# A change to a kernel

A Trainium2 kernel in Tile. Each change is traced through the code before it is run; then its result is given, and at the end why.

## The inputs

From the reference program:

~~~python
D_MODEL = 1024
BATCH = 1
SEQ = 256
DEPTH = 1
D_MIX = D_MODEL
NSA_HEADS = 8
NSA_KV_GROUPS = 2
NSA_HEAD_DIM = 64
NSA_HPG = NSA_HEADS // NSA_KV_GROUPS
CMP_BLOCK = 32
CMP_STRIDE = 16
CMP_HIDDEN = 256
SLC_BLOCK = 64
SLC_TOPK = 8
WINDOW = 512
FORCE_SCORE = 1e4
GLA_HEADS = 4
GLA_DK = 64
GLA_DV = 128
GLA_GATE_RANK = 16
GLA_TAU = 16.0
GLA_CHUNK = 64
ROPE_THETA = 500000.0
ROT_DIM = NSA_HEAD_DIM // 4
D_FF = 2816
CONV_W = 3
EPS = 1e-6
Q_BLOCK = 64
NEG = -1e30
NSA_Q_W = NSA_HEADS * NSA_HEAD_DIM
NSA_KV_W = NSA_KV_GROUPS * NSA_HEAD_DIM
GLA_QK_W = GLA_HEADS * GLA_DK
GLA_V_W = GLA_HEADS * GLA_DV
IN_SPLITS = [NSA_Q_W, 6 * NSA_KV_W, 3 * NSA_HEADS, GLA_QK_W, GLA_QK_W, GLA_V_W, GLA_GATE_RANK, GLA_V_W]
D_IN = sum(IN_SPLITS)
GRID_W = 64
D_CONV = 1024
CONV_WIDTH = 3
N_HEADS = 8
N_KV_HEADS = 2
HEAD_DIM = 128
AXIS_DIM = HEAD_DIM // 2
ROPE_THETA_2 = 10000.0
Q_BLOCK_2 = 128
D_Q = N_HEADS * HEAD_DIM
D_KV = N_KV_HEADS * HEAD_DIM
N_GROUPS = 8
EXPERTS_PER_GROUP = 8
def setup_inputs(seed=0):
    out = dict(first_inputs(seed))
    for name, value in second_inputs(seed + 1).items():
        if name != "x":
            out[name + "_2"] = value
    return out
def setup_inputs(seed=0):
    import zlib
    import numpy as np
    out = dict(_drawn_inputs(seed))
    spreads = {}
    factors = {'nsa_q_norm': 3.837,
     'nsa_k_norm': 4.188,
     'cmp_pos_k': 5.382,
     'norm1_g_2': 2.675,
     'q_norm_g_2': 8.0,
     'k_norm_g_2': 8.0,
     'norm2_g_2': 3.097}
    for name, (base, spread) in spreads.items():
        noise = np.random.default_rng([zlib.crc32(name.encode()), seed]).standard_normal(out[name].shape)
        drawn = base * np.exp(spread * noise) if base else spread * noise
        out[name] = __import__('jax').numpy.asarray(drawn.astype(out[name].dtype))
    for name, factor in factors.items():
        out[name] = (out[name] * factor).astype(out[name].dtype)
    return out
~~~

## The kernel

This version passes the check below. Parts that the changes do not touch are left out, as marked.

~~~python
from contextlib import ExitStack
import numpy as np
import concourse.bass as bass
import concourse.tile as tile
from concourse import mybir
from concourse._compat import with_exitstack
F32 = mybir.dt.float32
F32R = mybir.dt.float32r
BF = mybir.dt.bfloat16
I32 = mybir.dt.int32
AF = mybir.ActivationFunctionType
OP = mybir.AluOpType
AX = mybir.AxisListType
S, D = 256, 1024
EPS = 1e-6
NEG = -1e30
DFF = 2816
NE, DE = 64, 512
SLOTS = 32
RSQRT_MAGIC = float(0x5F3759DF)
def _consts():
    f = np.float32
# ... lines 23 to 33 left out
    def rope(t):
        a = (t.astype(f)[..., None] * inv).astype(f)
        cs, sn = np.cos(a).astype(f), np.sin(a).astype(f)
        return np.concatenate([cs, cs], -1), np.concatenate([-sn, sn], -1)
# ... lines 38 to 55 left out
CST, CLAY = _consts()
# ... lines 57 to 61 left out
PCOLS = _o
# ... lines 63 to 66 left out
RCOLS = _o
def _pack(inp):
    col = lambda a: np.asarray(a).reshape(-1, 128).T
    pe = lambda a: np.asarray(a)[0].reshape(16, 2, 64).transpose(1, 2, 0).reshape(128, 16)
    cw = np.asarray(inp["conv_w"])[0].reshape(3, 44, 128).transpose(2, 1, 0).reshape(128, 132)
    cw2 = np.asarray(inp["conv_w_2"])[0].reshape(3, 8, 128).transpose(2, 1, 0).reshape(128, 24)
    par = np.concatenate([col(inp["attn_norm"]), col(inp["ffn_norm"]), col(inp["norm1_g_2"]), col(inp["norm2_g_2"]),
                          cw, col(inp["conv_b"]), cw2, pe(inp["cmp_pos_k"]), pe(inp["cmp_pos_v"])], 1)
    r = lambda a: np.asarray(a).reshape(-1)
    row = np.concatenate([r(inp["nsa_q_norm"]), r(inp["nsa_k_norm"]), r(inp["gla_out_norm"]), r(inp["q_norm_g_2"]),
                          r(inp["k_norm_g_2"]), r(inp["norm2_g_2"])])[None]
    wg2 = np.concatenate([np.asarray(inp["gla_w_gate2"])[0], np.asarray(inp["gla_b_gate"])], 0)
    return np.ascontiguousarray(par), np.ascontiguousarray(row), np.ascontiguousarray(wg2)
@with_exitstack
def block_kernel(ctx: ExitStack, tc: tile.TileContext, A, out, dbg=None, stop=None):
    nc = tc.nc
    dbg = dbg or {}
    consts = ctx.enter_context(tc.tile_pool(name="consts", bufs=1))
    res = ctx.enter_context(tc.tile_pool(name="res", bufs=1))
    NR = 4
    ring = ctx.enter_context(tc.tile_pool(name="ring", bufs=NR))
    def dump(name, t):
        if name in dbg:
            nc.sync.dma_start(dbg[name], t)
    def load_raw(w, c0, n, name, k0=0, nk=8):
        t = ring.tile([128, nk, n], F32, name=name, tag="w")
        nc.sync.dma_start(t, w[k0 * 128:(k0 + nk) * 128, c0:c0 + n].rearrange("(k p) n -> p k n", p=128))
        return t
    dense = ExitStack()
    hla = dense.enter_context(tc.tile_pool(name="hla", bufs=4))
    xpool = dense.enter_context(tc.tile_pool(name="xpool", bufs=1))
    hlp = [[(hla, 4)], 0]
    def split(src, name, pool=None):
        sh = list(src.shape)
        if pool is None:
# ... lines 102 to 107 left out
            hi = pool.tile(sh, F32R, name=name + "h", tag="hi")
            lo = pool.tile(sh, F32R, name=name + "l", tag="lo")
        else:
            hi = pool.tile(sh, F32R, name=name + "h")
            lo = pool.tile(sh, F32R, name=name + "l")
        nc.scalar.activation(hi, src, AF.Copy)
        nc.vector.tensor_sub(lo, src, hi.bitcast(F32))
        return hi, lo
    def load_k(w, c0, n, name, k0=0, nk=8):
        out_, per = [], 1024 // n
        for k in range(k0, k0 + nk, 2 * per):
            raw = load_raw(w, c0, n, name, k, 2 * per)
            out_ += [(k + j * per, split(raw[:, j * per:(j + 1) * per], name)) for j in range(2)]
        return out_
    def load_c(w, c0, n, name):
        out_ = []
        for c in range(c0, c0 + n, 256):
            raw = load_raw(w, c, 256, name)
            out_ += [split(raw[:, :, j * 128:(j + 1) * 128], name) for j in range(2)]
        return out_
    xres = res.tile([128, 2, D], F32, name="xres")
    h1 = res.tile([128, 2, D], F32, name="h1")
    ident = consts.tile([128, 128], F32, name="ident")
    nc.scalar.dma_start(ident, A["ident"])
    par = consts.tile([128, PCOLS], F32, name="par")
# ... lines 133 to 135 left out
    cst = consts.tile([128, CST.shape[1]], F32, name="cst")
    def cc(k):
        o, n = CLAY[k]
        return cst[:, o:o + n]
    def pp(k):
        o, n = PLAY[k]
        return par[:, o:o + n]
    def rr(k):
        o, n = RLAY[k]
        return row[:, o:o + n]
    identb = consts.tile([128, 128], BF, name="identb")
    negb = consts.tile([128, 128], BF, name="negb")
    cmpb = consts.tile([128, 2, 16], BF, name="cmpb")
    beforeb = consts.tile([128, 128], BF, name="beforeb")
    onesb = consts.tile([128, 128], BF, name="onesb")
    def rsqrt_mean(ss, n, width, name):
        p = ss.shape[0]
        v = small.tile([p, n], F32, name=name + "v")
        nc.vector.tensor_scalar(v, ss, 1.0 / width, EPS, op0=OP.mult, op1=OP.add)
        y = small.tile([p, n], F32, name=name + "y")
        t = small.tile([p, n], F32, name=name + "t")
# ... lines 157 to 162 left out
        return y
    def copy(i, o, a, scale=None):
        if i % 2:
            nc.scalar.activation(o, a, AF.Copy, scale=1.0 if scale is None else scale)
        elif scale is None:
            nc.vector.tensor_copy(o, a)
        else:
            nc.vector.tensor_scalar(o, a, scale, None, op0=OP.mult)
    def gained_T(src, gain, pt_of, xp=None, half=None):
        hi, lo = xp or (xpool.tile([128, 8, S], F32R, name="xh"), xpool.tile([128, 8, S], F32R, name="xl"))
        for k2 in range(4) if half is None else (2 * half, 2 * half + 1):
            pt = pt_of()
            for k in range(2):
# ... lines 176 to 178 left out
            for k in range(2):
                kt = 2 * k2 + k
                p = pt[:, k * 256:k * 256 + 256]
                nc.scalar.activation(hi[:, kt], p, AF.Copy, scale=gain[:, kt:kt + 1])
                nc.vector.scalar_tensor_tensor(lo[:, kt], p, gain[:, kt:kt + 1], hi[:, kt].bitcast(F32),
                                               op0=OP.mult, op1=OP.subtract)
        return hi, lo
    def rstd_of(src, junk, name):
        sh = small.tile([128, 2, 2], F32, name=name + "sh")
        ss = small.tile([128, 2], F32, name=name + "ss")
        for h in range(2):
            for t in range(2):
                s = slice(h * 512, (h + 1) * 512)
                nc.scalar.activation(junk[:, s], src[:, t, s], AF.Square, accum_out=sh[:, h, t:t + 1])
        nc.vector.tensor_add(ss, sh[:, 0], sh[:, 1])
        return rsqrt_mean(ss, 2, D, name)
    def row_of(col, pool, pt_of, name):
        p = pt_of()
        for t in range(2):
            nc.tensor.matmul(p[:, t * 128:(t + 1) * 128], col[:, t:t + 1].to_broadcast([128, 128]), ident, start=True, stop=True)
        r = pool.tile([128, S], F32, name=name)
        nc.vector.tensor_copy(r, p[:, :S])
        return r
    def tokmm(o, xp, t, pieces, first=True, last=True):
        for j, (k0, wp) in enumerate(pieces):
            nk = wp[0].shape[1]
            n = 0
            for a, b in ((0, 0), (1, 0), (0, 1)):
                for k in range(nk):
                    nc.tensor.matmul(o, xp[a][:, k0 + k, t * 128:(t + 1) * 128], wp[b][:, k], start=(first and j == 0 and n == 0),
                                     stop=(last and j == len(pieces) - 1 and n == 3 * nk - 1))
                    n += 1
    def featmm(o, wp, xp, nk=8):
        n = 0
        for a, b in ((0, 0), (1, 0), (0, 1)):
            for k in range(nk):
                nc.tensor.matmul(o, wp[b][:, k], xp[a][:, k], start=(n == 0), stop=(n == 3 * nk - 1))
                n += 1
    TILE = dict(reuse_waits="tile")
    HL1 = 2
    w_in = A["w_in"]
    m1 = ExitStack()
    late = m1.enter_context(tc.tile_pool(name="late", bufs=1))
    small = m1.enter_context(tc.tile_pool(name="small1", bufs=2))
    mix = m1.enter_context(tc.tile_pool(name="mix", bufs=1))
    hlb = m1.enter_context(tc.tile_pool(name="hl1", bufs=HL1))
    hlp[0] = [(hla, 4), (hlb, HL1)]
    psum = m1.enter_context(tc.tile_pool(name="psum1", bufs=1, space=bass.MemoryType.PSUM))
    def pf(name="pf"):
        return psum.tile([128, 512], F32, name=name, tag="f", bufs=3)
    def pc_(name="pc"):
        return psum.tile([128, 512], F32, name=name, tag="c", bufs=2)
    def pt_(name="pt"):
        return psum.tile([128, 512], F32, name=name, tag="t", bufs=2)
    def po_(name="po"):
        return psum.tile([128, 512], F32, name=name, tag="o", bufs=1)
    xp = gained_T(xres, pp("attn_norm"), pf)
    cT = mix.tile([128, 2, S], F32, name="cT", tag="eT", bufs=2)
    pcv = pf()
    for i in range(2):
        raw = ring.tile([128, 8, 128], F32, name="w_cmp", tag="w")
        nc.sync.dma_start(raw, w_in[:, 512 + 128 * i:640 + 128 * i].rearrange("(k p) n -> p k n", p=128))
        featmm(pcv[:, i * 256:(i + 1) * 256], split(raw, "w_cmp"), xp)
    rstd = rstd_of(xres, h1[:, 1], "n1")
    row = mix.tile([128, 640], F32, name="row")
    nc.scalar.dma_start(row, A["row"][:, :640].to_broadcast([128, 640]))
    w_gg = mix.tile([128, 8, 48], F32, name="w_gg")
    nc.gpsimd.memset(w_gg, 0.0)
    nc.scalar.dma_start(w_gg[:, :, 0:24], w_in[:, 1280:1304].rearrange("(k p) n -> p k n", p=128))
    nc.scalar.dma_start(w_gg[:, :, 32:48], w_in[:, 2328:2344].rearrange("(k p) n -> p k n", p=128))
    wg2 = mix.tile([17, 256], F32, name="wg2")
    nc.scalar.dma_start(wg2, A["wg2"])
    w2c = mix.tile([128, 2, 2, 64], F32, name="w2c")
    nc.scalar.dma_start(w2c[:, 0], A["cmp_w2_k"].rearrange("(k p) n -> p k n", p=128))
    nc.scalar.dma_start(w2c[:, 1], A["cmp_w2_v"].rearrange("(k p) n -> p k n", p=128))
    qg = late.tile([128, 2, 8, 64], F32, name="qg", tag="qg_og")
    qsq = h1[:, 0].rearrange("p (t h d) -> p t h d", t=2, h=8)
    kg = mix.tile([128, 2, 4, 64], F32, name="kg", tag="kg_kdk")
    ksqq = mix.tile([128, 2, 4, 64], F32, name="ksqq", tag="ksqq_la")
    vv = mix.tile([128, 2, 4, 64], F32, name="vv")
    gt = mix.tile([128, 2, 8, 3], F32, name="gt")
    pqs = [pf(), pf()]
    wq = load_k(w_in, 0, 512, "w_q")
    nc.sync.dma_start(cst, A["cst"])
    nc.gpsimd.tensor_copy(identb, ident)
    nc.gpsimd.tensor_copy(negb, cc("negm"))
    nc.gpsimd.tensor_copy(cmpb, cc("cmpm").rearrange("p (t n) -> p t n", t=2))
    nc.gpsimd.tensor_copy(beforeb, cc("before"))
    nc.gpsimd.memset(onesb, 1.0)
    for pc in wq:
        for t in range(2):
            tokmm(pqs[t], xp, t, [pc], first=(pc[0] == 0), last=(pc[0] == 6))
    rrow = row_of(rstd, mix, pc_, "rrow1")
    rr2 = rrow[:, None, :].to_broadcast([128, 2, S])
    nc.vector.tensor_mul(cT, pcv.rearrange("p (i t) -> p i t", i=2), rr2)
    for t in range(2):
        pq = pqs[t]
        pq8 = pq.rearrange("p (h d) -> p h d", h=8)
        nc.scalar.activation(qsq[:, t], pq8, AF.Square, scale=rstd[:, t:t + 1])
        nc.vector.scalar_tensor_tensor(qg[:, t], pq8, rstd[:, t:t + 1], rr("qg")[:, None, :].to_broadcast([128, 8, 64]),
                                       op0=OP.mult, op1=OP.mult)
    pks = [pf(), pf()]
    for pc in load_k(w_in, 768, 512, "w_kv"):
        for t in range(2):
            tokmm(pks[t], xp, t, [pc], first=(pc[0] == 0), last=(pc[0] == 6))
    ggp = split(w_gg, "w_gg", pool=mix)
    for t in range(2):
        pk = pks[t]
        pk4 = pk.rearrange("p (b c g d) -> p b c g d", b=2, c=2, g=2)
        nc.scalar.activation(ksqq[:, t].rearrange("p (b g) d -> p b g d", b=2), pk4[:, :, 0], AF.Square, scale=rstd[:, t:t + 1])
        for b in range(2):
            nc.vector.scalar_tensor_tensor(kg[:, t, 2 * b:2 * b + 2], pk4[:, b, 0], rstd[:, t:t + 1],
                                           rr("kg")[:, 64 + 64 * b:128 + 64 * b][:, None, :].to_broadcast([128, 2, 64]),
                                           op0=OP.mult, op1=OP.mult)
        nc.scalar.activation(vv[:, t].rearrange("p (b g) d -> p b g d", b=2), pk4[:, :, 1], AF.Copy, scale=rstd[:, t:t + 1])
    pg = pc_()
    featmm(pg[:48, :S], ggp, xp)
    gl = mix.tile([17, S], F32, name="gl")
    nc.gpsimd.memset(gl, 1.0)
    nc.vector.tensor_mul(gl[:16], pg[32:48, :S], rrow[32:48])
    gr = mix.tile([128, S], F32, name="gr", tag="gr_pcT")
# ... lines 300 to 303 left out
        nc.tensor.transpose(pt[:, t * 128:(t + 1) * 128], gr[:, t * 128:(t + 1) * 128], ident)
    nc.scalar.activation(gt.rearrange("p t h c -> p t (h c)"), pt[:, :256].rearrange("p (t c) -> p t c", t=2)[:, :, :24],
                         AF.Tanh, scale=0.5)
    nc.vector.tensor_scalar(gt, gt, 0.5, 0.5, op0=OP.mult, op1=OP.add)
    nc.vector.tensor_mul(gt[:, :, :, 0], gt[:, :, :, 0], cc("cmpok")[:, :, None].to_broadcast([128, 2, 8]))
    qt = mix.tile([128, 2, S], F32, name="qt")
    kt_ = mix.tile([128, 2, S], F32, name="kt_")
    for i, dst in enumerate((qt, kt_)):
        pq = pf()
        for f, wp in enumerate(load_c(w_in, 1304 + 256 * i, 256, "w_gqk")):
            featmm(pq[:, f * 256:(f + 1) * 256], wp, xp)
        copy(i, dst.rearrange("p f t -> p (f t)"), pq)
    def rope1(x, nh, name):
        a = small.tile([128, 2, nh, 16], F32, name=name + "a", bufs=1)
        b = small.tile([128, 2, nh, 16], F32, name=name + "b", bufs=1)
        co = cc("ropec").rearrange("p (t d) -> p t d", t=2)
        si = cc("ropes").rearrange("p (t d) -> p t d", t=2)
        nc.vector.tensor_mul(a, x[:, :, :, 0:16], co[:, :, None, :].to_broadcast([128, 2, nh, 16]))
        nc.vector.tensor_mul(b[:, :, :, 0:8], x[:, :, :, 8:16], si[:, :, None, 0:8].to_broadcast([128, 2, nh, 8]))
        nc.vector.tensor_mul(b[:, :, :, 8:16], x[:, :, :, 0:8], si[:, :, None, 8:16].to_broadcast([128, 2, nh, 8]))
        nc.vector.tensor_add(x[:, :, :, 0:16], a, b)
    qss = small.tile([128, 16], F32, name="qss")
    nc.vector.tensor_reduce(qss, qsq.rearrange("p t h d -> p (t h) d"), axis=AX.X, op=OP.add)
    qrs = rsqrt_mean(qss, 16, 64, "qr")
    kss = small.tile([128, 8], F32, name="kss2")
    nc.vector.tensor_reduce(kss, ksqq.rearrange("p t h d -> p (t h) d"), axis=AX.X, op=OP.add)
    krs = rsqrt_mean(kss, 8, 64, "kr")
    qg3 = qg.rearrange("p t h d -> p (t h) d")
    nc.vector.tensor_mul(qg3, qg3, qrs[:, :, None].to_broadcast([128, 16, 64]))
    kg3 = kg.rearrange("p t h d -> p (t h) d")
    nc.vector.tensor_mul(kg3, kg3, krs[:, :, None].to_broadcast([128, 8, 64]))
    rope1(qg, 8, "rq")
    rope1(kg, 4, "rk")
    kd = h1[:, 1].rearrange("p (t h u d) -> p t h u d", t=2, h=4, u=2)
    for t in range(2):
        nc.scalar.activation(kd[:, t], kg[:, t][:, :, None, :].to_broadcast([128, 4, 2, 64]), AF.Copy)
    qT = mix.tile([128, 4, S], F32, name="qT")
    kT = mix.tile([128, 4, S], F32, name="kT")
    for t in range(2):
        pt = pt_()
        for p in range(4):
            nc.tensor.transpose(pt[:, p * 128:(p + 1) * 128], qg[:, t, 2 * p:2 * p + 2].rearrange("p a d -> p (a d)"), ident)
        nc.scalar.activation(qT[:, :, t * 128:(t + 1) * 128], pt.rearrange("p (a t) -> p a t", a=4), AF.Copy, scale=0.125)
        pt = pt_()
        for p in range(4):
            nc.tensor.transpose(pt[:, p * 128:(p + 1) * 128], kd[:, t, p].rearrange("p a d -> p (a d)"), ident)
        nc.vector.tensor_copy(kT[:, :, t * 128:(t + 1) * 128], pt.rearrange("p (a t) -> p a t", a=4))
    dump("qT", qT)
    dump("kT", kT)
    sel = mix.tile([128, 2, 2, 64], F32, name="sel")
# ... lines 354 to 357 left out
    tb = mix.tile([128, 2, 16, 2, 16], F32, name="tb", tag="tb_amq")
    nc.gpsimd.memset(tb, 0.0)
    for i, pe in enumerate((pp("pe_k"), pp("pe_v"))):
# ... lines 361 to 363 left out
        cd = late.tile([128, 2, 16, 16], F32, name="cd", tag="cd", bufs=2)
        nc.scalar.activation(cd.rearrange("p g a b -> p (g a b)"), pd, AF.Copy)
        for g in range(2):
            for h in range(2):
# ... lines 368 to 381 left out
    hid = mix.tile([128, 128], F32, name="hid")
# ... lines 383 to 385 left out
    hidT = mix.tile([128, 2, 2, 2, 16], F32, name="hidT")
    nc.vector.tensor_copy(hidT.rearrange("p a b c d -> p (a b c d)"), pt[:, :128])
    hv = mix.tile([128, 2, 2, 4, 16], F32, name="hv")
# ... lines 389 to 396 left out
    vc = mix.tile([128, 8, 64], F32, name="vc")
    vr = small.tile([128, 64], F32, name="vr", bufs=1)
    nc.scalar.activation(vr, pv[:, 0:64], AF.Copy)
    nc.gpsimd.tensor_mul(vc, vr[:, None, :].to_broadcast([128, 8, 64]),
                         cc("hmask")[:, :, None].to_broadcast([128, 8, 64]))
    kc = small.tile([32, 64], F32, name="kc", bufs=1)
    ksq = small.tile([32, 64], F32, name="ksq", bufs=1)
    kss = small.tile([32, 1], F32, name="kss")
# ... lines 405 to 407 left out
    ra = small.tile([32, 16], F32, name="kra")
    rb = small.tile([32, 2, 8], F32, name="krb")
# ... lines 410 to 413 left out
    kcd = small.tile([128, 2, 64], F32, name="kcd", bufs=1)
# ... lines 415 to 418 left out
    kcT = mix.tile([128, 2, 2, 16], F32, name="kcT")
    kct = small.tile([128, 2, 16], F32, name="kct")
# ... lines 421 to 423 left out
    mixh = late.tile([128, 8, S], F32R, name="mixh")
    mixl = late.tile([128, 8, S], F32R, name="mixl")
    def put_mix(k0, n, cols, p):
        nc.scalar.activation(mixh[:, k0:k0 + n, cols], p, AF.Copy)
        nc.vector.tensor_sub(mixl[:, k0:k0 + n, cols], p, mixh[:, k0:k0 + n, cols].bitcast(F32))
    la = mix.tile([128, 2, 256], F32, name="la", tag="ksqq_la")
    py = pf()
    for t in range(2):
        nc.tensor.matmul(py[:, t * 256:(t + 1) * 256], gl[:, t * 128:(t + 1) * 128], wg2, start=True, stop=True)
    e = mix.tile([128, 512], F32, name="gle", tag="eT", bufs=2)
    nc.scalar.activation(e, py, AF.Abs)
    nc.scalar.activation(e, e, AF.Exp, scale=-1.0)
    nc.scalar.activation(e, e, AF.Ln, bias=1.0)
    nc.vector.scalar_tensor_tensor(la.rearrange("p t f -> p (t f)"), py, 0.0, e, op0=OP.min, op1=OP.subtract)
    bT = mix.tile([128, 2, S], F32, name="bT")
    pb_ = pf()
    for f in range(2):
        for t in range(2):
            nc.tensor.matmul(pb_[:, f * 256 + t * 128:f * 256 + (t + 1) * 128], la[:, t, f * 128:(f + 1) * 128], cc("tri"),
                             start=True, stop=True)
    nc.vector.tensor_copy(bT.rearrange("p f t -> p (f t)"), pb_)
    b4 = bT.rearrange("p f (c i) -> p (f c) i", i=64)
    def decays(name, kind):
        e = mix.tile([128, 2, S], F32, name=name, tag="eT", bufs=2)
        src, sc_ = bT, (1.0 if kind == 0 else -1.0) / 16
        if kind == 2:
            nc.gpsimd.tensor_sub(e.rearrange("p f (c i) -> p (f c) i", i=64), b4, b4[:, :, 63:64].to_broadcast([128, 8, 64]))
            src = e
        nc.scalar.activation(e, src, AF.Exp, scale=sc_)
        nc.gpsimd.tensor_mul(e, e, rr2)
        return e
    dec = mix.tile([128, 8], F32, name="dec")
    nc.scalar.activation(dec[:, :, None], b4[:, :, 63:64], AF.Exp, scale=1.0 / 16)
    nc.vector.scalar_tensor_tensor(qt, qt, 0.125, decays("e0", 0), op0=OP.mult, op1=OP.mult)
    kdT = late.tile([128, 2, S], F32, name="kdT", tag="cd", bufs=2)
    nc.vector.tensor_mul(kdT, kt_, decays("e2", 2))
    nc.vector.tensor_mul(kt_, kt_, decays("e1", 1))
    pcT = mix.tile([128, S], F32, name="pcT", tag="gr_pcT")
    ptc = pt_("ptc")
    for t in range(2):
# ... lines 464 to 470 left out
        mx = small.tile([128, 8], F32, name="cmx")
        nc.vector.tensor_reduce(mx, sc3, axis=AX.X, op=OP.max)
        pc = mix.tile([128, 8, 16], F32, name="pc", bufs=2)
        nc.vector.tensor_sub(pc, sc3, mx[:, :, None].to_broadcast([128, 8, 16]))
        nc.scalar.activation(pc, pc, AF.Exp)
        sm = small.tile([128, 8], F32, name="csm")
        nc.vector.tensor_reduce(sm, pc, axis=AX.X, op=OP.add)
        nc.vector.reciprocal(sm, sm)
        nc.vector.tensor_mul(sm, sm, gt[:, t, :, 0])
        nc.vector.tensor_mul(pc, pc, sm[:, :, None].to_broadcast([128, 8, 16]))
        nc.tensor.transpose(ptc[:, t * 128:(t + 1) * 128], pc.rearrange("p h n -> p (h n)"), ident)
    nc.scalar.activation(pcT, ptc[:, :256], AF.Copy)
    kdk = mix.tile([128, 2, 256], F32, name="kdk", tag="kg_kdk")
    pt = pf()
    for t in range(2):
        for f in range(2):
            nc.tensor.transpose(pt[:, t * 256 + f * 128:t * 256 + (f + 1) * 128], kdT[:, f, t * 128:(t + 1) * 128], ident)
    nc.scalar.activation(kdk.rearrange("p t f -> p (t f)"), pt, AF.Copy)
    gv = h1[:, 0].rearrange("p (t v) -> p t v", t=2)
    go = h1[:, 1].rearrange("p (t v) -> p t v", t=2)
    for c0, dst in ((1816, gv), (2344, go)):
        pqs = [pf(), pf()]
        for pc in load_k(w_in, c0, 512, "w_gvo"):
            for t in range(2):
                tokmm(pqs[t], xp, t, [pc], first=(pc[0] == 0), last=(pc[0] == 6))
        for t in range(2):
            pq = pqs[t]
            nc.scalar.activation(dst[:, t], pq, AF.Copy if dst is gv else AF.Silu, scale=rstd[:, t:t + 1])
    st = [None]
    for c in range(3):
        t, hf = divmod(c, 2)
        hs = slice(hf * 64, hf * 64 + 64)
        pd = pf()
        for f in range(2):
            nc.tensor.matmul(pd[:, f * 256:(f + 1) * 256], kdk[hs, t, f * 128:(f + 1) * 128], gv[hs, t, f * 256:(f + 1) * 256],
                             start=True, stop=True)
        s_new = mix.tile([128, 2, 128], F32, name=f"st{c}")
        for f in range(2):
            for a in range(2):
                r = slice(a * 64, a * 64 + 64)
                src = pd[r, f * 256 + a * 128:f * 256 + (a + 1) * 128]
                if c == 0:
                    nc.vector.tensor_copy(s_new[r, f], src)
                else:
                    nc.vector.scalar_tensor_tensor(s_new[r, f], st[c][r, f], dec[r, f * 4 + c:f * 4 + c + 1], src,
                                                   op0=OP.mult, op1=OP.add)
        st.append(s_new)
    og = late.tile([128, 2, 4, 128], F32, name="og", tag="qg_og")
    for t in range(2):
        amq = mix.tile([128, 2, 2, 2, 128], F32, name="amq", tag="tb_amq")
        am, osq = amq[:, 0], amq[:, 1]
        for a in range(2):
            r = slice(a * 64, a * 64 + 64)
            pa = pf()
            for f in range(2):
                nc.tensor.matmul(pa[:, f * 128:(f + 1) * 128], kt_[r, f, t * 128:(t + 1) * 128],
# ... lines 527 to 529 left out
        for a in range(2):
            r = slice(a * 64, a * 64 + 64)
            pa = pf()
            for f in range(2):
                h = 2 * f + a
                o = pa[:, f * 128:(f + 1) * 128]
                nc.tensor.matmul(o, am[:, a, f], gv[:, t, h * 128:(h + 1) * 128], start=True, stop=False, skip_group_check=True)
                for hf in range(2):
                    c = 2 * t + hf
# ... lines 539 to 544 left out
        oss = small.tile([128, 4], F32, name="oss")
        nc.vector.tensor_reduce(oss, osq.rearrange("p f a d -> p (f a) d"), axis=AX.X, op=OP.add)
        ors = rsqrt_mean(oss, 4, 128, "or")
        nc.gpsimd.tensor_mul(go[:, t].rearrange("p (h d) -> p h d", h=4), go[:, t].rearrange("p (h d) -> p h d", h=4),
                             rr("gla_out")[:, None, :].to_broadcast([128, 4, 128]))
        for h in range(4):
            nc.vector.scalar_tensor_tensor(og[:, t, h], og[:, t, h], ors[:, h:h + 1], go[:, t, h * 128:(h + 1) * 128],
                                           op0=OP.mult, op1=OP.mult)
        pt = pf()
        for h in range(4):
            nc.tensor.transpose(pt[:, h * 128:(h + 1) * 128], og[:, t, h], ident)
        put_mix(4, 4, slice(t * 128, (t + 1) * 128), pt.rearrange("p (h t) -> p h t", h=4))
    for p in range(4):
        po = po_()
        for t in range(2):
# ... lines 560 to 572 left out
            for a in range(2):
                h = 2 * p + a
                sc = scs[a]
                mx = small.tile([128, 2], F32, name="smx", bufs=4)
                nc.vector.tensor_reduce(mx, sc.rearrange("p (b k) -> p b k", b=2)[:, :, :nk], axis=AX.X, op=OP.max, negate=True)
                pb = mix.tile([128, 2, 256], F32, name="pb", bufs=2)
                sm = small.tile([128, 2], F32, name="ssm", bufs=4)
# ... lines 580 to 591 left out
                pT = mix.tile([128, 4, 128], F32, name="pT", bufs=2)
                copy(a, pT[:, :nb].rearrange("p a b -> p (a b)"), pt[:, :nb * 128])
                pts.append(pT)
            for i in range(-1, nb):
                for a in range(2):
                    h = 2 * p + a
                    o = po[a * 64:(a + 1) * 64, t * 128:(t + 1) * 128]
                    if i < 0:
                        nc.tensor.matmul(o, vc[:, h], pcT[:, t * 128:(t + 1) * 128], start=True, stop=False,
                                         skip_group_check=True, tile_position=(0, a * 64))
                    else:
                        b, k = divmod(i, t + 1)
                        nc.tensor.matmul(o, vv[:, k, 2 * b + g], pts[a][:, i], start=False, stop=(i == nb - 1),
# ... lines 605 to 607 left out
    dump("mixT", mixh.bitcast(F32))
    accs = [[pf("acc"), pf("acc")], [pf("acc"), pc_("acc")]]
    def add_h1(n):
        for q in range(2):
            for t in range(2):
                c = slice(n * 512 + q * 256, n * 512 + (q + 1) * 256)
                nc.vector.tensor_add(h1[:, t, c], accs[n][t][:, q * 256:(q + 1) * 256], xres[:, t, c])
    for k0 in (4, 0):
        for n in range(2):
            for pc in load_k(A["w_out"], n * 512, 512, "w_out", k0=k0, nk=4):
                for t in range(2):
                    tokmm(accs[n][t], (mixh, mixl), t, [pc], first=(pc[0] == 4), last=(pc[0] == 2))
            if k0 == 0:
                add_h1(n)
    hp = None
    for half in range(2):
        hp = gained_T(h1, pp("ffn_norm"), pt_, hp, half)
    m1.close()
    dump("h1", h1)
    if stop == "mix":
        return dense.close()
    m2 = ExitStack()
    hlb = m2.enter_context(tc.tile_pool(name="hl2", bufs=6, **TILE))
    hlp[0] = [(hlb, 6), (hla, 4)]
    hlp[1] = 0
    small = m2.enter_context(tc.tile_pool(name="small2", bufs=2, **TILE))
    ff = m2.enter_context(tc.tile_pool(name="ff", bufs=1, **TILE))
    wk = m2.enter_context(tc.tile_pool(name="wkf", bufs=4, **TILE))
    psum = m2.enter_context(tc.tile_pool(name="psum2", bufs=1, space=bass.MemoryType.PSUM, **TILE))
    def pf(name="pf"):
        return psum.tile([128, 512], F32, name=name, tag="f", bufs=4)
    cw = pp("conv_w").rearrange("p (c j) -> p c j", j=3)
    cb = pp("conv_b")
    acc = [psum.tile([128, 512], F32, name=f"acc{i}") for i in range(4)]
    NCH = DFF // 128
    LAG = 2
    raws, rawd, gps = {}, {}, {}
    def up_split(ch):
        if ch % 2 == 0:
            raws[ch // 2] = [load_raw(A["w_up"], u * DFF + ch * 128, 256, f"w_up{u}") for u in range(2)]
        c = ch % 2
        return [split(raws[ch // 2][u][:, :, c * 128:(c + 1) * 128], f"w_up{u}") for u in range(2)]
    def down(ch):
        if ch % 2 == 0:
            rawd[0] = load_raw(A["w_down"], 0, D, "w_down", k0=ch, nk=2)
        wd = split(rawd[0][:, ch % 2:ch % 2 + 1], "w_down")
        gp = gps.pop(ch)
        for h in range(2):
            for t in range(2):
                for i, (a, b_) in enumerate(((0, 0), (1, 0), (0, 1))):
                    nc.tensor.matmul(acc[2 * t + h], gp[a][:, t * 128:(t + 1) * 128], wd[b_][:, 0, h * 512:(h + 1) * 512],
                                     start=(ch == 0 and i == 0), stop=(ch == NCH - 1 and i == 2))
    def up_mm(ch, cur):
        pu = pf()
        for kh in range(2):
            for u in range(2):
                for i, (a, b_) in enumerate(((0, 0), (1, 0), (0, 1))):
                    for k in range(4 * kh, 4 * kh + 4):
                        nc.tensor.matmul(pu[:, u * 256:(u + 1) * 256], cur[u][b_][:, k], hp[a][:, k],
                                         start=(kh == 0 and u == 0 and i == 0 and k == 0), stop=(i == 2 and k == 7),
                                         skip_group_check=True)
        return pu
    pus = [up_mm(ch, up_split(ch)) for ch in range(2)]
    rstd = rstd_of(h1, ff.tile([128, D], F32, name="junk2"), "n2")
    rrow = row_of(rstd, ff, pf, "rrow2")
    rr2 = rrow[:, None, :].to_broadcast([128, 2, S])
    nxt = up_split(2)
    for ch in range(NCH):
        if ch < 2:
            pu = pus[ch]
        else:
            cur, nxt = nxt, (up_split(ch + 1) if ch + 1 < NCH else None)
            pu = up_mm(ch, cur)
        v = wk.tile([128, 2, S], F32, name="v")
        nc.vector.tensor_mul(v, pu.rearrange("p (u t) -> p u t", u=2), rr2)
        us = []
        for u in range(2):
            k = u * NCH + ch
            uc = wk.tile([128, S], F32, name=f"uc{u}")
            nc.scalar.activation(uc, v[:, u], AF.Identity, scale=cw[:, k, 2:3], bias=cb[:, k:k + 1])
            nc.vector.scalar_tensor_tensor(uc[:, 1:], v[:, u, :255], cw[:, k, 1:2], uc[:, 1:], op0=OP.mult, op1=OP.add)
            nc.vector.scalar_tensor_tensor(uc[:, 2:], v[:, u, :254], cw[:, k, 0:1], uc[:, 2:], op0=OP.mult, op1=OP.add)
            us.append(uc)
        nc.scalar.activation(us[0], us[0], AF.Silu)
        g = wk.tile([128, S], F32, name="g")
        nc.gpsimd.tensor_mul(g, us[0], us[1])
        gh = wk.tile([128, S], F32R, name="gh")
        gl_ = wk.tile([128, S], F32R, name="gl")
        nc.scalar.activation(gh, g, AF.Copy)
        nc.gpsimd.tensor_sub(gl_, g, gh.bitcast(F32))
        gps[ch] = (gh, gl_)
# ... lines 699 to 703 left out
    for q in range(4):
        for t in range(2):
            s = slice(q * 256, (q + 1) * 256)
            nc.vector.tensor_add(h2[:, t, s], acc[2 * t + q // 2][:, q % 2 * 256:(q % 2 + 1) * 256], h1[:, t, s])
    m2.close()
    dump("h2", h2)
# ... lines 710 to 712 left out
    small = m3.enter_context(tc.tile_pool(name="small3", bufs=2, **TILE))
    mx3 = m3.enter_context(tc.tile_pool(name="m3", bufs=1, **TILE))
    wk = m3.enter_context(tc.tile_pool(name="wk3", bufs=2, **TILE))
    hlb = m3.enter_context(tc.tile_pool(name="hl3", bufs=2, **TILE))
    hlp[0] = [(hlb, 2), (hla, 4)]
    hlp[1] = 0
    psum = m3.enter_context(tc.tile_pool(name="psum3", bufs=1, space=bass.MemoryType.PSUM, **TILE))
    def pf(name="pf"):
        return psum.tile([128, 512], F32, name=name, tag="f", bufs=4)
    def pc_(name="pc"):
        return psum.tile([128, 512], F32, name=name, tag="c", bufs=2)
    def pt_(name="pt"):
        return psum.tile([128, 512], F32, name=name, tag="t", bufs=2)
    w_in2 = A["w_in_2"]
    row2 = wk.tile([128, 2, 128], F32, name="row2", bufs=1)
    nc.scalar.dma_start(row2.rearrange("p a d -> p (a d)"), A["row"][:, 384:640].to_broadcast([128, 256]))
    up = gained_T(h2, pp("norm1"), pf)
    q2 = mx3.tile([128, 2, 8, 128], F32, name="q2", tag="q2_ml")
    k2 = wk.tile([128, 2, 2, 128], F32, name="k2", bufs=1)
    q2s = h1.rearrange("p t (h d) -> p t h d", h=8)
    k2s = wk.tile([128, 2, 2, 128], F32, name="k2s", bufs=1)
    v2 = wk.tile([128, 2, 2, 128], F32, name="v2", bufs=1)
    for j in (2, 0, 1):
        pos = [pf(), pf()]
        for pc in load_k(w_in2, 3072 + 512 * j, 512, "w_qkv"):
            for t in range(2):
                tokmm(pos[t], up, t, [pc], first=(pc[0] == 0), last=(pc[0] == 6))
        if j == 2:
            rstd = rstd_of(h2, wk.tile([128, D], BF, name="junk3", bufs=1), "n3")
        for t in range(2):
            po = pos[t]
            nh = 4 if j < 2 else 2
            p3 = po[:, :nh * 128].rearrange("p (h d) -> p h d", h=nh)
            dst, dsq, h0, g_ = (q2, q2s, 4 * j, 0) if j < 2 else (k2, k2s, 0, 1)
            nc.scalar.activation(dsq[:, t, h0:h0 + nh], p3, AF.Square, scale=rstd[:, t:t + 1])
            nc.vector.scalar_tensor_tensor(dst[:, t, h0:h0 + nh], p3, rstd[:, t:t + 1],
                                           row2[:, g_][:, None, :].to_broadcast([128, nh, 128]), op0=OP.mult, op1=OP.mult)
            if j == 2:
                nc.scalar.activation(v2[:, t].rearrange("p h d -> p (h d)"), po[:, 256:512], AF.Copy, scale=rstd[:, t:t + 1])
    rrow = row_of(rstd, mx3, pf, "rrow3")
    rrow2 = mx3.tile([128, S], F32, name="rrow3sq")
    nc.vector.tensor_mul(rrow2, rrow, rrow)
# ... lines 755 to 757 left out
    qT2 = mx3.tile([128, 8, S], F32, name="qT2", tag="q2_mh")
    kT2 = wk.tile([128, 2, S], F32, name="kT2", bufs=1)
    for x, xs, nh, xT, nm in ((k2, k2s, 2, kT2, "rk2"), (q2, q2s, 8, qT2, "rq2")):
        ss = small.tile([128, 2 * nh], F32, name=nm + "ss")
        nc.vector.tensor_reduce(ss, xs.rearrange("p t h d -> p (t h) d"), axis=AX.X, op=OP.add)
        rs = rsqrt_mean(ss, 2 * nh, 128, nm)
        for t in range(2):
# ... lines 765 to 772 left out
            for h0 in range(0, nh, 4):
# ... lines 774 to 777 left out
                copy(t, xT[:, h0:h0 + n, t * 128:(t + 1) * 128], pt[:, :n * 128].rearrange("p (a t) -> p a t", a=n),
                     scale=None if nh == 2 else 128.0 ** -0.5)
    oh_ = mx3.tile([128, 8, S], F32R, name="oh_")
    ol_ = mx3.tile([128, 8, S], F32R, name="ol_")
    for h in range(8):
        g = h // 4
        sc = pc_()
        pb = wk.tile([128, 2, 256], F32, name="pb2", bufs=2)
        mx = small.tile([128, 2], F32, name="mx2", bufs=4)
        sm = small.tile([128, 2], F32, name="sm2", bufs=4)
# ... lines 788 to 799 left out
        pT = wk.tile([128, 2, 256], F32, name="pT2", bufs=2)
        copy(h, pT.rearrange("p a b -> p (a b)"), pt)
        po = pc_()
        for k in range(2):
            nc.tensor.matmul(po[:, :256], v2[:, k, g], pT[:, k], start=(k == 0), stop=(k == 1))
        nc.scalar.activation(oh_[:, h], po[:, :256], AF.Copy)
        nc.vector.tensor_sub(ol_[:, h], po[:, :256], oh_[:, h].bitcast(F32))
    op_ = (oh_, ol_)
    czh = mx3.tile([128, 8, S], F32R, name="czh")
    czl = mx3.tile([128, 8, S], F32R, name="czl")
    cw2 = pp("conv_w2").rearrange("p (c j) -> p c j", j=3)
    for b in range(4):
        p1s = [pf(), pf()]
        p2 = pf()
        for i, c0 in enumerate((1024, 2048)):
            for c, wp in enumerate(load_c(w_in2, c0 + 256 * b, 256, "w_ccx")):
                featmm(p1s[c][:, i * 256:(i + 1) * 256], wp, up)
        for c, wp in enumerate(load_c(w_in2, 256 * b, 256, "w_cb")):
            featmm(p2[:, c * 256:(c + 1) * 256], wp, up)
        for c in range(2):
            ch = 2 * b + c
            p1 = p1s[c]
            u = wk.tile([128, S], F32, name="cu")
            z = wk.tile([128, S], F32, name="cz")
            nc.vector.tensor_mul(u, p1[:, :256], rrow2)
            nc.vector.tensor_mul(u, p1[:, 256:], u)
            nc.scalar.activation(z, u, AF.Copy, scale=cw2[:, ch, 1:2])
            nc.vector.scalar_tensor_tensor(z[:, 1:], u[:, :255], cw2[:, ch, 0:1], z[:, 1:], op0=OP.mult, op1=OP.add)
            nc.vector.scalar_tensor_tensor(z[:, :255], u[:, 1:], cw2[:, ch, 2:3], z[:, :255], op0=OP.mult, op1=OP.add)
            nc.gpsimd.tensor_mul(z, z, rrow)
            nc.vector.tensor_mul(z, p2[:, c * 256:(c + 1) * 256], z)
            nc.scalar.activation(czh[:, ch], z, AF.Copy)
            nc.gpsimd.tensor_sub(czl[:, ch], z, czh[:, ch].bitcast(F32))
    czp = (czh, czl)
    mh = mx3.tile([128, 8, S], F32R, name="mh", tag="q2_mh")
    ml = mx3.tile([128, 8, S], F32R, name="ml", tag="q2_ml")
    for b in range(4):
        p1s, p2s = [pf(), pf()], [pf(), pf()]
        for i, (w, c0, xin, dst) in enumerate(((w_in2, 4608, up, p1s), (w_in2, 5632, up, p1s), (A["w_conv_out_2"], 0, czp, p2s),
                                               (A["w_attn_out_2"], 0, op_, p2s))):
            for c, wp in enumerate(load_c(w, c0 + 256 * b, 256, f"w_g{i}")):
                featmm(dst[c][:, (i % 2) * 256:(i % 2 + 1) * 256], wp, xin)
        for c in range(2):
            ch = 2 * b + c
            sg = wk.tile([128, 2, S], F32, name="sg")
            nc.vector.tensor_mul(sg, p1s[c].rearrange("p (u t) -> p u t", u=2), rr2)
            nc.scalar.activation(sg, sg, AF.Tanh, scale=0.5)
            nc.gpsimd.tensor_scalar(sg, sg, 0.5, 0.5, op0=OP.mult, op1=OP.add)
            nc.vector.tensor_mul(sg, p2s[c].rearrange("p (u t) -> p u t", u=2), sg)
            m = wk.tile([128, S], F32, name="m")
            nc.gpsimd.tensor_add(m, sg[:, 0], sg[:, 1])
            nc.scalar.activation(mh[:, ch], m, AF.Copy)
            nc.gpsimd.tensor_sub(ml[:, ch], m, mh[:, ch].bitcast(F32))
    h3 = h1
    for n in range(2):
        pos = [pf(), pf()]
        for pc in load_k(A["w_o_2"], n * 512, 512, "w_o"):
            for t in range(2):
                tokmm(pos[t], (mh, ml), t, [pc], first=(pc[0] == 0), last=(pc[0] == 6))
        for t in range(2):
            c = slice(n * 512, (n + 1) * 512)
# ... lines 861 to 867 left out
    ring2 = ctx.enter_context(tc.tile_pool(name="ring2", bufs=NR2, **TILE))
    small = ctx.enter_context(tc.tile_pool(name="small4", bufs=1, **TILE))
    mo = ctx.enter_context(tc.tile_pool(name="mo", bufs=1, **TILE))
    wk = ctx.enter_context(tc.tile_pool(name="wk4", bufs=2, **TILE))
    psum = ctx.enter_context(tc.tile_pool(name="psum4", bufs=1, space=bass.MemoryType.PSUM, **TILE))
    def ps(name="ps"):
        return psum.tile([128, 512], F32, name=name, tag="f", bufs=4)
    n_exp = [0]
    def load_exp(w, k0, nk, name):
        p, tag = (ring, "w") if n_exp[0] % (NR + NR2) < NR else (ring2, "w2")
        n_exp[0] += 1
        n = w.shape[1]
        t = p.tile([128, nk, n], F32, name=name, tag=tag)
        nc.sync.dma_start(t, w[k0 * 128:(k0 + nk) * 128].rearrange("(k p) n -> p k n", p=128))
        return t
    hf = xres
    wr = mo.tile([128, 8, 72], F32, name="wr")
    g2row = wk.tile([128, D], F32, name="g2row", tag="y")
# ... lines 886 to 888 left out
    fT = [wk.tile([128, 8, 128], F32, name="fT", tag="xg") for _ in range(2)]
    for k2 in range(4):
        for t in range(2):
# ... lines 892 to 894 left out
            for k in range(2):
                kt = 2 * k2 + k
                gain = pp("norm2")[:, kt:kt + 1]
                if k:
                    nc.scalar.activation(fT[t][:, kt], pt[:, 128:256], AF.Copy, scale=gain)
                else:
                    nc.vector.tensor_scalar(fT[t][:, kt], pt[:, :128], gain, None, op0=OP.mult)
    rstd = rstd_of(h3, hf[:, 1], "n4")
    lg = mo.tile([128, 2, 72], F32, name="lg")
    for t in range(2):
        po = ps()
        for k in range(8):
            nc.tensor.matmul(po[:, :72], fT[t][:, k], wr[:, k], start=(k == 0), stop=(k == 7))
        nc.vector.tensor_scalar(lg[:, t], po[:, :72], rstd[:, t:t + 1], None, op0=OP.mult)
    for t in range(2):
        nc.vector.scalar_tensor_tensor(hf[:, t], h3[:, t], rstd[:, t:t + 1], g2row, op0=OP.mult, op1=OP.mult)
    dump("lg", lg)
    iota = cc("iota")
# ... lines 913 to 915 left out
    gm = small.tile([128, 2], F32, name="gm")
    goh = small.tile([128, 2, 8], F32, name="goh")
    gix = small.tile([128, 2], F32, name="gix")
# ... lines 919 to 923 left out
    rm = small.tile([128, 2, 64], F32, name="rm")
    top = small.tile([128, 2, 8], F32, name="top")
    tix = small.tile([128, 2, 8], mybir.dt.uint32, name="tix")
    tif = small.tile([128, 2, 2], F32, name="tif")
# ... lines 928 to 935 left out
    E1 = mo.tile([128, 2, 64], F32, name="E1")
    E2 = mo.tile([128, 2, 64], F32, name="E2")
    Em = mo.tile([128, 2, 64], F32, name="Em")
    Eb = mo.tile([128, 2, 64], BF, name="Eb")
# ... lines 940 to 947 left out
    rk = mo.tile([128, 2, 64], F32, name="rk")
# ... lines 949 to 953 left out
    ge = small.tile([128, 2, 8], F32, name="ge")
    nc.vector.tensor_sub(ge, gl8, gm[:, :, None].to_broadcast([128, 2, 8]))
    nc.scalar.activation(ge, ge, AF.Exp)
    pgs = small.tile([128, 2], F32, name="pgs")
    nc.vector.tensor_reduce(pgs, ge, axis=AX.X, op=OP.add)
    we = small.tile([128, 2], F32, name="we")
    nc.vector.tensor_sub(we, top[:, :, 1], top[:, :, 0])
    nc.scalar.activation(we, we, AF.Exp)
    w1_ = small.tile([128, 2], F32, name="w1_")
    nc.vector.scalar_tensor_tensor(w1_, we, 1.0, pgs, op0=OP.add, op1=OP.mult)
    nc.vector.reciprocal(w1_, w1_)
    w2_ = small.tile([128, 2], F32, name="w2_")
    nc.vector.tensor_mul(w2_, we, w1_)
    Wm = mo.tile([128, 2, 64], F32, name="Wm")
# ... lines 968 to 970 left out
    most = mo.tile([128, 1], F32, name="most")
    nc.vector.tensor_reduce(most, pr[:, 128:192], axis=AX.X, op=OP.max)
    most_i = mo.tile([128, 1], I32, name="most_i")
# ... lines 974 to 977 left out
    oacc = [psum.tile([128, 512], F32, name=f"oacc{i}") for i in range(4)]
    for b4_ in range(NE // 4):
        oh = wk.tile([128, 2, 4, 32], F32, name="oh")
# ... lines 981 to 983 left out
        xg = wk.tile([128, 8, 128], F32, name="xg")
# ... lines 985 to 991 left out
        for i in range(4):
# ... lines 993 to 998 left out
            sw = wk.tile([128, 2, 4, 32], F32, name="sw")
# ... lines 1000 to 1005 left out
            swT = wk.tile([128, 2, 128], F32, name="swT")
            nc.scalar.activation(swT.rearrange("p t k -> p (t k)"), pt[:, :256], AF.Copy)
            ph = ps()
            for k in range(8):
# ... lines 1010 to 1014 left out
            a = wk.tile([128, 128], F32, name="a")
            nc.scalar.activation(a, ph[:, 0:128], AF.Silu)
            nc.vector.tensor_mul(a, ph[:, 128:256], a)
            pt = ps()
            nc.tensor.transpose(pt[:, :128], a, ident)
            aT = wk.tile([128, 128], F32, name="aT")
            nc.vector.tensor_copy(aT, pt[:, :128])
            y = wk.tile([128, D], F32, name="y")
# ... lines 1023 to 1037 left out
    with tc.If(most_r > SLOTS):
        ecur = mo.tile([128, 1], F32, name="ecur")
        nc.vector.memset(ecur, 0.0)
        with tc.For_i(0, NE) as e:
            wo = {}
            for src, nk, n in (("w1_2", 4, DE), ("w3_2", 4, DE), ("w2_2", 2, D)):
                wo[src] = [ring2.tile([128, nk, n], F32, name="wo", tag="w2") for _ in range(2)]
# ... lines 1045 to 1047 left out
            rke = wk.tile([128, 2], F32, name="rke")
            wme = wk.tile([128, 2], F32, name="wme")
            jk = wk.tile([128, 64], F32, name="jk")
            for t in range(2):
                for src, dst in ((rk, rke), (Wm, wme)):
                    nc.vector.scalar_tensor_tensor(jk, iota[:, 0:64], ecur, src[:, t], op0=OP.is_equal, op1=OP.mult,
                                                   accum_out=dst[:, t:t + 1])
            nc.vector.tensor_scalar(ecur, ecur, 1.0, None, op0=OP.add)
            for r in range(2):
                nc.vector.tensor_scalar(rke, rke, -float(SLOTS if r == 0 else 128), None, op0=OP.add)
                so = wk.tile([128, 2, 128], F32, name="so", tag="oh")
                sw = wk.tile([128, 2, 128], F32, name="swo", tag="sw")
# ... lines 1060 to 1062 left out
                xg = wk.tile([128, 8, 128], F32, name="xgo", tag="xg")
# ... lines 1064 to 1074 left out
                aa = wk.tile([128, 2, 512], F32, name="ao", tag="y")
# ... lines 1076 to 1086 left out
                swT = wk.tile([128, 2, 128], F32, name="swTo", tag="swT")
                nc.scalar.activation(swT.rearrange("p t k -> p (t k)"), pt[:, :256], AF.Copy)
                for h in range(2):
# ... lines 1090 to 1093 left out
                    y = wk.tile([128, 512], F32, name="yo", tag="y")
# ... lines 1095 to 1101 left out
_BIG = ["x", "w_in", "cmp_w1_k", "cmp_w2_k", "cmp_w1_v", "cmp_w2_v", "w_out", "w_up", "w_down", "w_in_2", "w_conv_out_2",
        "w_attn_out_2", "w_o_2", "w_group_2", "w_router_2", "w1_2", "w3_2", "w2_2"]
def arrays_of(inputs):
    par, row, wg2 = _pack(inputs)
    a = {"ident": np.eye(128, dtype=np.float32), "cst": CST, "par": par, "row": row, "wg2": wg2}
    for n in _BIG:
        v = np.ascontiguousarray(inputs[n])
        a[n] = v.reshape(v.shape[1:])
    return a
def kernel(**inputs):
    import concourse.bacc as bacc
    from concourse.bass_utils import run_bass_kernel_spmd
    arrays = arrays_of(inputs)
    nc = bacc.Bacc("TRN2", target_bir_lowering=False, num_devices=1)
    A = {n: nc.dram_tensor("in_" + n, a.shape, mybir.dt.from_np(a.dtype), kind="ExternalInput").ap() for n, a in arrays.items()}
    out = nc.dram_tensor("out_0_dram", (S, D), F32, kind="ExternalOutput").ap()
    with tile.TileContext(nc) as tc:
        block_kernel(tc, A, out)
    r = run_bass_kernel_spmd(nc, [{"in_" + n: a for n, a in arrays.items()}], core_ids=[0])
    return r.results[0]["out_0_dram"].reshape(1, S, D)
~~~

## The check

Each version is built for the chip and then run in the instruction-level simulator with its race detector on. The run must end, and the outputs must be finite and agree with the reference within bounds. A version can fail by a data race, a semaphore race, a deadlock, NaN or inf, wrong values, a read of memory that it has not written, or a refusal by the build. The simulator fills memory that was never written with NaN and refuses most reads of bytes that still belong to an earlier tile. Tile gives a tile its slot at its first write; tiles of one tag take their slots in the order in which the code first writes them, while other ready work may be reordered; a deadlock over slots is found when the kernel is built. The race detector takes semaphore waits and drains, with what follows from them, as order. Queue order serves between TensorE's matmuls and transposes, except in the row-tile case below; on another engine it does not order a compute instruction's write after an earlier compute instruction's read, whatever the distance. It also counts as data races, when nothing orders them, two engines on one PSUM bank and 32-partition quadrant, reads included; two matmuls from different row tiles of one tiling mode into one bank and quadrant; and two Pool instructions in which different Q7 cores both read or both write the same 16 partitions, the cores being counted from each operand's start partition. A wait on an engine's compute instruction covers its earlier compute instructions. Most reads of SBUF or PSUM bytes last written under another tensor's name are refused, padding included.

## Change 1, to the kernel above

~~~diff
--- before.py
+++ after.py
@@ -313,6 +313,16 @@
         for f, wp in enumerate(load_c(w_in, 1304 + 256 * i, 256, "w_gqk")):
             featmm(pq[:, f * 256:(f + 1) * 256], wp, xp)
         copy(i, dst.rearrange("p f t -> p (f t)"), pq)
+    gv = h1[:, 0].rearrange("p (t v) -> p t v", t=2)
+    go = h1[:, 1].rearrange("p (t v) -> p t v", t=2)
+    def gvo(c0, dst, func):
+        pqs = [pf(), pf()]
+        for pc in load_k(w_in, c0, 512, "w_gvo"):
+            for t in range(2):
+                tokmm(pqs[t], xp, t, [pc], first=(pc[0] == 0), last=(pc[0] == 6))
+        for t in range(2):
+            nc.scalar.activation(dst[:, t], pqs[t], func, scale=rstd[:, t:t + 1])
+    gvo(1816, gv, AF.Copy)
     def rope1(x, nh, name):
         a = small.tile([128, 2, nh, 16], F32, name=name + "a", bufs=1)
         b = small.tile([128, 2, nh, 16], F32, name=name + "b", bufs=1)
@@ -435,6 +445,7 @@
     nc.scalar.activation(e, e, AF.Exp, scale=-1.0)
     nc.scalar.activation(e, e, AF.Ln, bias=1.0)
     nc.vector.scalar_tensor_tensor(la.rearrange("p t f -> p (t f)"), py, 0.0, e, op0=OP.min, op1=OP.subtract)
+    gvo(2344, go, AF.Silu)
     bT = mix.tile([128, 2, S], F32, name="bT")
     pb_ = pf()
     for f in range(2):
@@ -486,16 +497,6 @@
         for f in range(2):
             nc.tensor.transpose(pt[:, t * 256 + f * 128:t * 256 + (f + 1) * 128], kdT[:, f, t * 128:(t + 1) * 128], ident)
     nc.scalar.activation(kdk.rearrange("p t f -> p (t f)"), pt, AF.Copy)
-    gv = h1[:, 0].rearrange("p (t v) -> p t v", t=2)
-    go = h1[:, 1].rearrange("p (t v) -> p t v", t=2)
-    for c0, dst in ((1816, gv), (2344, go)):
-        pqs = [pf(), pf()]
-        for pc in load_k(w_in, c0, 512, "w_gvo"):
-            for t in range(2):
-                tokmm(pqs[t], xp, t, [pc], first=(pc[0] == 0), last=(pc[0] == 6))
-        for t in range(2):
-            pq = pqs[t]
-            nc.scalar.activation(dst[:, t], pq, AF.Copy if dst is gv else AF.Silu, scale=rstd[:, t:t + 1])
     st = [None]
     for c in range(3):
         t, hf = divmod(c, 2)
~~~

### Trace

1. The hunks in order.
 - Hunk 1: defines `gv` (h1[:, 0]), `go` (h1[:, 1]) and `gvo`, and runs `gvo(1816, gv, AF.Copy)` right before `def rope1`. It touches PSUM tag "f" (3 banks), ring tag "w", the hi/lo pools, `xp` and `rstd`.
 - Hunk 2: runs `gvo(2344, go, AF.Silu)` after `la` is written and before `bT`. It uses the same tags and writes h1[:, 1].
 - Hunk 3: removes the old loop after `kdk`. The `st` loop keeps reading `gv`.
 - Left out: parts of `_consts`, `gained_T`, `rsqrt_mean` and `split`, among other lines.

2. Can tag "f" jam at the first call? The last "f" tiles before it are the two `pq` tiles of the `qt`/`kt_` loop, each evacuated by `copy`. `gvo` then takes two of three banks. Pieces have pc[0] = 0, 2, 4, 6 (n = 512, per = 2). The first starts the group (k0 = 0), the middle ones accumulate, and pc[0] == 6 stops it. Two ACT reads then free both banks. No later instruction is needed for a release, so nothing waits in a circle here.

3. Can it jam at the second call? `py` is an "f" tile whose last printed read is the `scalar_tensor_tensor` into `la`, written before the call. `pb_` is allocated afterwards. Two banks suffice, and `kt_`, `e` and `la` are in SBUF. This closes.

4. Ring and splits: each call loads two raws of [128, 8, 512]/2, i.e. nk = 4, n = 512, 8 KiB per partition. Each raw is split into two pieces that the matmuls consume at once. Slots are released in the written order. The pools do not grow, and no new tile tag appears.

5. Are `rstd` and `xp` still valid? `rstd` comes from `rsqrt_mean` under name "n1". The next `small` tiles have names "qr", "kr" and so on, so that tag is not reused. `xp` lives in `xpool` and is rewritten only by the later printed `gained_T` calls. Both calls read written bytes.

6. Who else owns h1[:, 1] around the second call? `kd = h1[:, 1].rearrange(...)` is written by ACT and read by `nc.tensor.transpose(..., kd[:, t, p]..., ident)` for t = 0, 1. Those reads precede `gvo(2344, ...)` in the code, so Tile's WAR dependency holds the Silu write until they finish. No later printed line reads `kd`.

7. Who else owns h1[:, 0] around the first call? `qsq = h1[:, 0].rearrange("p (t h d) -> p t h d", t=2, h=8)` covers 2·8·64 = 1024 columns, and `gv` covers 2·512 = 1024, so they are the same bytes. The writer is `nc.scalar.activation(qsq[:, t], pq8, AF.Square, scale=rstd[:, t:t + 1])`, for t = 0 and 1. The reader is `nc.vector.tensor_reduce(qss, qsq.rearrange("p t h d -> p (t h) d"), ...)`. Before the change the gv write came far after this reader. Now `gvo(1816, gv, AF.Copy)` stands between writer and reader.

8. Does anything close that? Tile takes dependencies from trace order: the gv write waits for the Square write (WAW), and the reduce waits for the gv write (RAW). This is well ordered, so no race is reported. The tensor is h1 throughout, so no stale-name refusal applies. The reduce therefore sums V projections: column 0 of `qss` is the sum of gv[:, 0, 0:64], column 8 the sum of gv[:, 1, 0:64].

9. What does that sum do? Squares gave a sum ≥ 0. V projections are signed, so across 128 × 16 sums many are negative. `rsqrt_mean(qss, 16, 64, "qr")` forms v = ss/64 + 1e-6, and EPS does not lift a typical negative mean above zero. The rest of the function is left out, but its result is an inverse square root, which has no finite value for v < 0. The constant `RSQRT_MAGIC` points to the bit-pattern seed. If so, v = -1 gives a signed seed pattern 1597463007 + 1082130432/2 = 2138528223, just under the infinity pattern 2139095040, about 3e38. A Newton step squares that and overflows; smaller |v| passes the infinity pattern and starts as NaN.

10. Spread: `nc.vector.tensor_mul(qg3, qg3, qrs...)` puts inf/NaN in q. `rope1` adds products of it, and scores, softmax, mix and output inherit NaN. Only a protective clamp in the unseen lines could keep values finite, and then q would still be wrongly normalised.

11. Ranking: the overwrite of `qsq` before its reduction is certain on every schedule. Non-finite values are expected first, at `qrs`. The lesser alternative is finite but wrong output. No slot, bank or race fault was found. The forecast is failure by NaN or inf.

Verdict before the run: it produces NaN or inf (chance of passing: 2 in 100).

### Result

The version produced NaN or inf.

~~~text
NonfiniteError: qry_640 has 69 nan elements, 3.369140625%
~~~

## Trying a fix

Steps 7 to 10 found this fault: `gv` overwrites `qsq` before `qss` sums it. The 69 NaN elements of `qry_640` fit step 10, being 3.369140625% of 2048 values. The reduction must precede `gvo(1816, gv, AF.Copy)`; moving it up keeps the early projection in place.

~~~diff
--- before.py
+++ after.py
@@ -323,4 +323,6 @@
         for t in range(2):
             nc.scalar.activation(dst[:, t], pqs[t], func, scale=rstd[:, t:t + 1])
+    qss = small.tile([128, 16], F32, name="qss")
+    nc.vector.tensor_reduce(qss, qsq.rearrange("p t h d -> p (t h) d"), axis=AX.X, op=OP.add)
     gvo(1816, gv, AF.Copy)
     def rope1(x, nh, name):
@@ -333,6 +335,4 @@
         nc.vector.tensor_mul(b[:, :, :, 8:16], x[:, :, :, 0:8], si[:, :, None, 8:16].to_broadcast([128, 2, nh, 8]))
         nc.vector.tensor_add(x[:, :, :, 0:16], a, b)
-    qss = small.tile([128, 16], F32, name="qss")
-    nc.vector.tensor_reduce(qss, qsq.rearrange("p t h d -> p (t h) d"), axis=AX.X, op=OP.add)
     qrs = rsqrt_mean(qss, 16, 64, "qr")
     kss = small.tile([128, 8], F32, name="kss2")
~~~

`qss` now sums the squares, and the `gv` write waits for that read, so `qrs` gets nonnegative means. The moved tile adds no space and needs nothing from `gvo`, so no slot cycle appears. For `go`, the `kd` transposes already come first. What remains is a left-out line that uses h1 or holds an "f" bank across the second call; no printed line points to one, so a pass is likely. Chance of passing: 92 in 100.

The patched version passed the check.

The run confirms the early overwrite of `qsq` as the fault, and the patch cures it; the patched version was not run on a chip. "fit step 10" is one step off: `rsqrt_mean` names its tile `y` `name + "y"`, so `qry` is step 9's. Both early calls stay; given up is only that the `gv` write waits for the reduce. A separate tile for `qsq` would also serve; its space is untested.

## Why change 1 failed

Two names for the same bytes are one store, and program order defines which value a read gets; the rule comes from the code. Tile orders the accesses faithfully, so no race arises. A chip would reduce the same V values and also get a wrong q norm. In the starting kernel the late position of the `gv` loop protected `qsq`.

The trace in hindsight. The forecast was right. Steps 7 and 8 decided it.

The mechanism in step 9 rests on left-out lines. Its sum is right, 1597463007 + 541065216 = 2138528223, below 2139095040. Its claim that every smaller |v| starts as NaN does not follow, though: from 1 down to about 0.93 in size the sum still lies below the infinity pattern, and below about 0.23 it also passes the int32 limit of 2147483647, and what is stored then depends on left-out lines. Step 9 expected many negative sums and few elements are NaN, so the guessed path to NaN is unconfirmed; a logical shift would leave small negatives finite (not run). Step 10's claim that "Only a protective clamp" could keep values finite is likewise a guess.

The trace named no second fault, and the patched version, which passed with both early `gvo` calls in place, showed none.

To carry over. When a write is moved earlier into a buffer viewed under several names, list every view of those bytes and check that each earlier value's last reader stands before the new position, and that no other write to those bytes stands between the new position and the last reader of the moved value. Tile keeps the written order of conflicting accesses to one tensor, so such an overwrite gives wrong data without any race report.
